# A change to a kernel

A Trainium2 kernel in Tile. Each change is traced through the code before it is run; then its result is given, and at the end why.

## The inputs

From the reference program:

~~~python
D_MODEL = 1024
BATCH = 1
SEQ = 1024
DEPTH = 2
DEC_BATCH = 8
DEC_SEQ = 1
PAST_LEN = 1024
PAGE_SIZE = 128
N_MIXERS = 2
N_A = (DEPTH + 1) // 2
N_B = DEPTH // 2
D_RNN = D_MODEL
LRU_BLOCKS = 4
LRU_BW = D_RNN // LRU_BLOCKS
LRU_C = 8.0
CONV_W = 4
N_HEADS = 16
N_KV = 4
GROUP = N_HEADS // N_KV
HEAD_DIM = 64
Q_DIM = N_HEADS * HEAD_DIM
KV_DIM = N_KV * HEAD_DIM
QKV_DIM = Q_DIM + 2 * KV_DIM
WINDOW = 128
BLOCK = WINDOW
D_FF = 4 * D_MODEL
RMS_EPS = 1e-6
NEG_INF = -1e30
kernel_name = "hybrid_rglru_swa_sink_decoder_step"
_drawn_inputs = setup_inputs
def setup_inputs(seed: int = 0) -> dict:
    key = jax.random.key(seed)
    ks = jax.random.split(key, 24)
    f32 = jnp.float32
    w_buf = min(WINDOW, PAST_LEN)
    def nrm(k, shape, scale):
        return jax.random.normal(k, shape, f32) * scale
    u = jax.random.uniform(ks[15], (N_A, D_RNN), f32, minval=0.9, maxval=0.999)
    a_base = u ** (1.0 / LRU_C)
    lam = jnp.log(a_base) - jnp.log1p(-a_base)
    return {
        "x_prompt": nrm(ks[0], (BATCH, SEQ, D_MODEL), 1.0),
        "x_sample": nrm(ks[1], (DEC_BATCH, DEC_SEQ, D_MODEL), 1.0),
        "state_rglru_h": nrm(ks[2], (N_A, DEC_BATCH, D_RNN), 0.5),
        "state_rglru_conv": nrm(ks[3], (N_A, DEC_BATCH, CONV_W - 1, D_RNN), 1.0),
        "cache_swa_k": nrm(ks[4], (N_B, DEC_BATCH, w_buf, N_KV, HEAD_DIM), 1.0),
        "cache_swa_v": nrm(ks[5], (N_B, DEC_BATCH, w_buf, N_KV, HEAD_DIM), 1.0),
        "norm_mix_g": 1.0 + nrm(ks[6], (DEPTH, D_MODEL), 0.02),
        "norm_mlp_g": 1.0 + nrm(ks[7], (DEPTH, D_MODEL), 0.02),
        "lru_w_in": nrm(ks[8], (N_A, D_MODEL, 2 * D_RNN), D_MODEL ** -0.5),
        "lru_conv_w": nrm(ks[9], (N_A, CONV_W, D_RNN), CONV_W ** -0.5),
        "lru_conv_b": nrm(ks[10], (N_A, D_RNN), 0.01),
        "lru_w_a": nrm(ks[11], (N_A, LRU_BLOCKS, LRU_BW, LRU_BW), LRU_BW ** -0.5),
        "lru_b_a": nrm(ks[12], (N_A, D_RNN), 0.01),
        "lru_w_x": nrm(ks[13], (N_A, LRU_BLOCKS, LRU_BW, LRU_BW), LRU_BW ** -0.5),
        "lru_b_x": nrm(ks[14], (N_A, D_RNN), 0.01),
        "lru_lambda": lam,
        "lru_w_out": nrm(ks[16], (N_A, D_RNN, D_MODEL), D_RNN ** -0.5),
        "attn_w_qkv": nrm(ks[17], (N_B, D_MODEL, QKV_DIM), D_MODEL ** -0.5),
        "attn_q_norm": 1.0 + nrm(ks[18], (N_B, HEAD_DIM), 0.02),
        "attn_k_norm": 1.0 + nrm(ks[19], (N_B, HEAD_DIM), 0.02),
        "attn_sinks": nrm(ks[20], (N_B, N_HEADS), 0.5),
        "attn_w_out": nrm(ks[21], (N_B, Q_DIM, D_MODEL), Q_DIM ** -0.5),
        "mlp_w_up": nrm(ks[22], (DEPTH, D_MODEL, D_FF), D_MODEL ** -0.5),
        "mlp_w_down": nrm(ks[23], (DEPTH, D_FF, D_MODEL), 0.7 * D_FF ** -0.5),
    }
def setup_inputs(seed=0):
    import zlib
    import numpy as np
    out = dict(_drawn_inputs(seed))
    spreads = {}
    factors = {'norm_mlp_g': 2.911,
     'lru_b_a': 25.613,
     'lru_b_x': 8.0,
     'attn_q_norm': 45.392,
     'attn_k_norm': 7.856,
     'attn_sinks': 200.0}
    for name, (base, spread) in spreads.items():
        noise = np.random.default_rng([zlib.crc32(name.encode()), seed]).standard_normal(out[name].shape)
        drawn = base * np.exp(spread * noise) if base else spread * noise
        out[name] = __import__('jax').numpy.asarray(drawn.astype(out[name].dtype))
    for name, factor in factors.items():
        out[name] = (out[name] * factor).astype(out[name].dtype)
    return out
~~~

## The kernel

This version passes the check below. Parts that the changes do not touch are left out, as marked.

~~~python
import math
from contextlib import ExitStack
import numpy as np
import concourse.bass as bass
import concourse.tile as tile
from concourse import mybir
from concourse._compat import with_exitstack
F32 = mybir.dt.float32
F32R = mybir.dt.float32r
AF = mybir.ActivationFunctionType
ALU = mybir.AluOpType
PSUM = bass.MemoryType.PSUM
P = 128
D = 1024
M8 = D // P
SEQ = 1024
NS = 8
T = SEQ + NS
CH = T // 3
NCH = 3
DFF = 4096
NB = SEQ // P
HALF = T // 2
NCK = 5
NSP = [14, 15]
CHUNKS = [[range(3 * c, min(3 * c + 3, 14)) for c in range(NCK)],
          [[14, 0, 1]] + [range(3 * c - 1, 3 * c + 2) for c in range(1, NCK)]]
KEPT = [None, 14]
RQ = 2 * P * 3
QT = T // 4
KCOLS = [slice(c * CH, (c + 1) * CH) for c in range(NCH)]
QCOLS = [slice(0, 3 * P), slice(3 * P, 6 * P), slice(6 * P, T)]
NPAIR = DFF // (2 * P)
EPS = 1e-6
MASKED = 256.0 * 1e30
SLOPES = [2.0 ** (-8.0 * (h + 1) / 16.0) for h in range(16)]
HEAD_PERM = [((2 * (t // 4) + u) * 4 + t % 4) for t in range(8) for u in range(2)]
VEC = {}
# ... lines 39 to 47 left out
NVEC = _off
C_DIST, C_ID, C_BLK = 0, 256, 384
NCONST = 512
LRU = [(s[0], int(s[1])) for s in (
    "c1 c0 x4 g0 c2 c3 r0 c4 x5 s0 g1 c5 r1 x7 x6 s1 g2 r2 s2 c7 o5 c6 o0 o1 o3 g3 r3 s3 o6 o2 o4 o7").split()]
@with_exitstack
def trunk(ctx: ExitStack, tc: tile.TileContext, I, O):
    nc = tc.nc
    pe, act, dve, pool, sp = nc.tensor, nc.scalar, nc.vector, nc.gpsimd, nc.sync
    cp = ctx.enter_context(tc.tile_pool(name="cp", bufs=1))
    ap = ctx.enter_context(tc.tile_pool(name="ap", bufs=33))
    wp = ctx.enter_context(tc.tile_pool(name="wp", bufs=12))
    rp = ctx.enter_context(tc.tile_pool(name="rp", bufs=2))
# ... lines 61 to 65 left out
    def swap_banks(name):
        open_banks.close()
        psum["pool"] = open_banks.enter_context(tc.tile_pool(name=name, bufs=8, space=PSUM, reuse_waits="tile"))
    swap_banks("p0")
    def swap_small(name, bufs, width=CH):
        open_small.close()
        small["kind"] = name[0]
        small["width"] = width
        small["pool"] = open_small.enter_context(tc.tile_pool(name=name, bufs=bufs, reuse_waits="tile"))
    swap_small("s0", 9)
    cnt = [0]
    def nm(s):
        cnt[0] += 1
        return f"{s}{cnt[0]}"
    def A(s="a"):
        return ap.tile([P, T], F32, tag="A", name=nm(s))
    def W(s="w"):
        return wp.tile([P, T], F32, tag="W", name=nm(s))
    def S(s="s", n=CH):
        t = small["pool"].tile([P, small["width"]], F32, tag="S", name=nm(s))
        return t if n == small["width"] else t[:, :n]
    BANKS = {"N": 1, "P": 3, "S": 2, "T": 1, "O": 1}
    ring = ["P", "P", "P", "S", "S", "T", "O"]
    turn = [0]
    def B(tag=None):
        if tag is None:
            tag = ring[turn[0] % len(ring)]
            turn[0] += 1
        return psum["pool"].tile([P, 512], F32, tag=tag, bufs=BANKS[tag], name=nm("b" + tag))
    def DB(tag):
        return psum["pool"].tile([P, 1024], F32, tag="D" + tag, bufs=2 if tag == "G" else 1, name=nm("bD"))
    def quarters(x):
        return x.rearrange("p (b c) -> p b c", b=2)
    def inner(d):
        return quarters(d)[:, :, 0:QT]
    def r_(x):
        return x.bitcast(F32R)
    def cs(c):
        return c if isinstance(c, slice) else slice(c * CH, (c + 1) * CH)
    con = cp.tile([P, NCONST], F32, name="con")
    ones = cp.tile([P, P], F32, name="ones")
    pool.memset(ones, 1.0 / D)
    vec = cp.tile([P, NVEC], F32, name="vec")
    aux = cp.tile([P, CH], F32, name="aux")
# ... lines 110 to 113 left out
    def V(n, m=0):
        o, _ = VEC[n]
        return vec[:, o + m:o + m + 1]
    def VV(n):
        o, w = VEC[n]
        return vec[:, o:o + w]
    eps = V("eps")
    raws = []
    def fetch(n):
        while len(raws) < min(n, len(units)):
# ... lines 124 to 127 left out
            if not direct:
                raws.append(small["pool"].tile([P, RQ], F32, tag="Q", name=nm("raw")))
            elif name[:2] == "ds" and j >= 2:
                raws.append(A("raw"))
            else:
                raws.append(rp.tile([P, D], F32, tag="R", name=nm("raw")))
# ... lines 134 to 141 left out
    def split_unit(raw, alloc, eng, parts=1):
        hi, lo = alloc("wh"), alloc("wl")
        for q in range(parts):
            sl = slice(q * D // parts, (q + 1) * D // parts)
            act.copy(r_(hi[:, sl]), raw[:, sl])
            eng.tensor_tensor(r_(lo[:, sl]), raw[:, sl], hi[:, sl], ALU.subtract)
        return hi, lo
    units = []
    loaded = {}
    def add_units(name, src, n, alloc=lambda j: W):
        for j in range(n):
            units.append((name, j, src[j], alloc(j)))
# ... lines 154 to 171 left out
    index = {(n, j): k for k, (n, j, _, _) in enumerate(units)}
    nloaded = [0]
    def ensure(k):
        while nloaded[0] <= min(k, len(units) - 1):
            n, j, _, alloc = units[nloaded[0]]
            fetch(nloaded[0] + (4 if n[:2] == "dn" else 2))
            if alloc is None:
                loaded[(n, j)] = raws[nloaded[0]]
            else:
                loaded[(n, j)] = split_unit(raws[nloaded[0]], alloc, dve, 2 if nloaded[0] < 4 else 1)
            nloaded[0] += 1
    def unit(n, j, ahead=2):
        k = index[(n, j)]
        for _ in range(ahead):
            if k + 1 < len(units) and units[k + 1][3] is not None:
                k += 1
        ensure(k)
        return loaded.pop((n, j))
    def passes(w, x):
        (wh, wl), (xh, xl) = w, x
        return ((wh, xh), (wh, xl), (wl, xh))
    def mm_steps(outs, w, xs, chunks, col=lambda k: k * P, ks=None):
        nk = len(xs)
        for k in ks or range(nk):
            for a, (wt, xt) in enumerate(passes(w if isinstance(w, tuple) else w[k], xs[k])):
                for o, c in zip(outs, chunks):
                    last["mm"] = pe.matmul(o, lhsT=r_(wt[:, col(k):col(k) + P]), rhs=r_(xt[:, cs(c)]),
                                           start=(k == 0 and a == 0), stop=(k == nk - 1 and a == 2)).ins
            yield
    def run(steps):
        for _ in steps:
            pass
    def mm_group(*args, **kw):
        run(mm_steps(*args, **kw))
    def banks3(tag=None):
        return [B(tag)[:, :CH] for _ in range(NCH)]
    def proj(w, xs, **kw):
        for c in range(NCH):
            o = B()[:, :CH]
            mm_group([o], w, xs, [c], **kw)
            yield c, o
    last = {}
    def proj_many(ws, xs, evac, cols):
        for c in range(NCH):
            for i, w in enumerate(ws):
                sl = cols[i][c]
                o = B()[:, :sl.stop - sl.start]
                mm_group([o], w, xs, [sl])
                evac(i, c, o)
    def split_act_dve(hi, lo, src, sl, eng=dve):
        act.copy(r_(hi[:, sl]), src)
        eng.tensor_tensor(r_(lo[:, sl]), src, hi[:, sl], ALU.subtract)
    def block_sums(ps, s, w):
        hi, lo = S("shi"), S("slo")
        act.copy(r_(hi), s)
        dve.tensor_tensor(r_(lo), s, hi, ALU.subtract)
        pe.matmul(ps, lhsT=r_(w), rhs=r_(hi), start=True, stop=False)
        pe.matmul(ps, lhsT=r_(w), rhs=r_(lo), start=False, stop=True)
    class SumSq:
        def __init__(self, eng=dve):
            self.eng = eng
            self.last = None
            self.parts = []
        def add(self, x, m):
            s = S("sq")
            sq = act.activation(s, x, AF.Square).ins
            if m in (0, M8 - 1) or (m == M8 // 2 and self.eng is not dve):
                self.parts.append(s)
            else:
                eng = self.eng if m < M8 // 2 else dve
                self.last = eng.tensor_tensor(self.parts[-1], self.parts[-1], s, ALU.add).ins
            return sq, self.last
        def total(self, ps):
            s = self.parts[0]
            for x in self.parts[1:]:
                dve.tensor_tensor(s, s, x, ALU.add)
            block_sums(ps, s, ones)
    def rstd_m2(ps, out=None):
        r0, q = S("r0"), S("q")
        act.activation(q, ps, AF.Ln, bias=eps)
        act.activation(r0, q, AF.Exp, scale=-0.5)
        last["rstd"] = act.activation(q, r0, AF.Square).ins
        dve.scalar_tensor_tensor(q, ps, eps, q, ALU.add, ALU.mult)
        out = r0 if out is None else out
        dve.scalar_tensor_tensor(out, q, -3.0, r0, ALU.add, ALU.mult)
        return out
    def token_factors(ssq, out=None):
        ps = B("N")[:, :CH]
        with tc.high_priority():
            ssq.total(ps)
            return rstd_m2(ps, out)
    def norm_chunk(ssq, xs, gname, hs, c, engs=(dve, dve)):
        r = token_factors(ssq)
        for m in range(M8):
            t = S("t")
            dve.scalar_tensor_tensor(t, xs[m][:, cs(c)], V(gname, m), r, ALU.mult, ALU.mult)
            split_act_dve(hs[m][0], hs[m][1], t, cs(c), engs[m % 2])
    def pin_tables():
        tc.keep_in_program_order(act.preload_act_table_set("natural_log_exp_and_others"))
    def down_steps(w, srcs, xs, gname, hs, before=None, after=None, col=lambda m, k: k * P, early=0):
        for c in range(NCH):
            ssq = SumSq() if gname else None
# ... lines 274 to 290 left out
            if gname:
                norm_chunk(ssq, xs, gname, hs, c)
    def entry_steps(w, srcs, xs, gname, r, spill, before, after, early=(), grow=None):
        stats = []
        for c in range(NCH):
# ... lines 296 to 326 left out
    def factors(stat, ps):
        ssq, out = stat
        ssq.total(ps[:, :CH])
        rstd_m2(ps[:, :CH], out)
    def out_proj(name, srcs, xsrc, gname, r, spill, **kw):
        xs, ws = [], []
        def grow(n):
            while len(xs) < n:
                xs.append(A("x"))
                sp.dma_start(xs[-1], xsrc[len(xs) - 1])
        def need(n, x=True):
            while len(ws) < n:
                ws.append(unit(name, len(ws), 0))
            if x:
                grow(n)
        rs["tok"] = xs
        return xs, need, grow, entry_steps(lambda m: ws[m], srcs, xs, gname, r, spill, grow=grow, **kw)
    H0, H1 = slice(0, HALF), slice(HALF, T)
    def op_of(src, alloc, n):
        t = alloc("op")
        act.copy(r_(t[:, 0:n]), src)
        dve.tensor_tensor(r_(t[:, n:2 * n]), src, t[:, 0:n], ALU.subtract)
        return t[:, 0:n], t[:, n:2 * n]
    def op_at(hi, lo):
        act.copy(r_(hi), lo)
        dve.tensor_tensor(r_(lo), lo, hi, ALU.subtract)
        return hi, lo
    class TokenOps:
        def __init__(self, xs):
            self.pairs = [(xs[2 * j], xs[2 * j + 1]) for j in range(4)]
            self.ops = {n: [] for n in ("B11", "B21", "T3", "T2", "T1", "T4", "B22")}
        def make(self, name, js=range(4)):
            for j in js:
                self.ops[name].append(getattr(self, name)(*self.pairs[j], j))
        def early(self, m):
            j = m // 2
            if m < 4:
                self.make("B11", [m])
            if m >= 6:
                self.make("B21", (2 * m - 12, 2 * m - 11))
            e, o = self.pairs[j]
            if m % 2 == 0:
                dve.tensor_tensor(e[:, H0], e[:, H1], e[:, H0], ALU.subtract)
            else:
                dve.tensor_tensor(e[:, H1], o[:, H1], e[:, H1], ALU.subtract)
        def B11(self, e, o, j):
            return op_of(e[:, H0], A, HALF)
        def B21(self, e, o, j):
            return op_of(o[:, H0], A, HALF)
        def B22(self, e, o, j):
            return op_of(o[:, H1], A, HALF)
        def T3(self, e, o, j):
            return op_of(e[:, H1], A, HALF)
        def T2(self, e, o, j):
            dve.tensor_tensor(e[:, H1], o[:, H1], e[:, H0], ALU.subtract)
            return op_of(e[:, H1], A, HALF)
        def T1(self, e, o, j):
            return op_of(e[:, H0], A if j else W, HALF)
        def T4(self, e, o, j):
            dve.tensor_tensor(o[:, H0], o[:, H0], e[:, H1], ALU.subtract)
            return op_of(o[:, H0], A, HALF)
    BY = {1: ("A11", "B11"), 2: ("A12", "B21"), 3: ("S4", "B22"), 4: ("A22", "T4"),
          5: ("S1", "T1"), 6: ("S2", "T2"), 7: ("S3", "T3")}
    LOOK = 4
    ORDER = (1, 2, 6, 7, 5, 4, 3)
    FINAL = (1, 2, 6, 7, 5, 3, 4)
    LASTS = (("up", NPAIR - 1), ("dn", 4 * NCK - 1))
    SOON = (8, 9, 10, 11, 12, 13, 15)
    PROG = [("up", q, i) for q in (0, 1) for i in (1, 2)] + [("up", q, i) for i in (3, 7, 6, 5, 4) for q in (0, 1)]
    PROG += [("up", q, i) for q in range(2, NPAIR) for i in (FINAL if ("up", q) in LASTS else ORDER)]
    NUP = len(PROG)
    PROG += [("dn", b, i) for b in range(4 * NCK) for i in (FINAL if ("dn", b) in LASTS else ORDER)]
    SUMS = {"S1": ("A21", "A22", ALU.add), "S2": ("S1", "A11", ALU.subtract),
            "S3": ("A11", "A21", ALU.subtract), "S4": ("A12", "S2", ALU.subtract)}
    class PairWeights:
        def __init__(self, layer):
            self.layer = layer
            self.builds = []
            for key in dict.fromkeys((kind, q) for kind, q, _ in PROG):
                names = ["A11", "A12", "+S1", "+S2", "+S3", "S2", "+S4", "A22", "S3", "S1", "S4"]
                if key in (("up", 0), ("up", 1)):
                    names = ["A11", "A12", "+S1", "+S2", "+S3", "+S4", "A22", "S4", "S3", "S2", "S1"]
                self.builds += [(key, n) for n in names]
            self.src = {}
            self.ops = {}
            self.n = 0
# ... lines 413 to 430 left out
        def build(self, upto):
            while self.n < min(upto, len(self.builds)):
                key, name = self.builds[self.n]
                if name[0] == "+":
                    self.source(key, name[1:])
                else:
                    x = self.source(key, name)
                    self.ops[key, name] = op_of(x, W, self.src[key]["w"])
                self.n += 1
        def take(self, n):
            kind, q, i = PROG[n]
            k = (kind, q), BY[i][0]
            self.build(self.builds.index(k) + 1)
            return self.ops.pop(k)
        def look(self, n):
            kind, q, i = PROG[n]
            if n < 2 * len(ORDER):
                upto = self.builds.index(((kind, q), BY[i][0])) + 1 + LOOK
            else:
                upto = self.builds.index(((kind, q), "A11")) + SOON[ORDER.index(i)]
            self.build(upto)
    def product(d, first, w, xs):
        n = len(xs)
        for j, (xh, xl) in enumerate(xs):
            for a, (wt, xt) in enumerate(((w[0], xh), (w[0], xl), (w[1], xh))):
                for b in range(2):
                    ins = pe.matmul(d[:, 512 * b:512 * b + QT], lhsT=r_(wt[:, j * P:j * P + P]),
                                    rhs=r_(xt[:, QT * b:QT * b + QT]),
                                    start=first and j == 0 and a == 0, stop=j == n - 1 and a == 2,
                                    skip_group_check=not first).ins
        return ins
    def ahead_of_up(tok, pw, m):
        if 1 <= m <= 3:
            pw.build((0, 2, 7, 11)[m])
        tok.early(m)
    def load(src, n):
        t = A("tl")
        pool.dma_start(t[:, n:2 * n], src)
        return t[:, 0:n], t[:, n:2 * n]
    PLACE = {n: slice(k * HALF, (k + 1) * HALF) for k, n in enumerate(("B11", "T3", "B21", "B22", "T1", "T2", "T4"))}
    class Ahead:
        def __init__(self, layer):
            self.sums = hsum[layer]
            self.chunks = CHUNKS[layer]
            self.left = {c: [(BY[i][1], p) for i in ORDER for p in ks if p != KEPT[layer]] for c, ks in enumerate(self.chunks)}
            self.count = {c: len(x) for c, x in self.left.items()}
            self.ops = {c: {n: [] for n in PLACE} for c in range(NCK)}
            self.raw = []
        def fetch(self, c, upto, step):
            done = self.count[c] - len(self.left[c])
            for _ in range(max(0, min(upto - done, len(self.left[c])))):
                name, p = self.left[c].pop(0)
                self.raw.append((step, c, name, load(self.sums[p][:, PLACE[name]], HALF)))
        def split(self, step):
            with tc.issue_after(last["copy"]):
                while self.raw and self.raw[0][0] <= step - 4:
                    _, c, name, t = self.raw.pop(0)
                    self.ops[c][name].append(op_at(*t))
    def sums_of(e, o, to):
        t = small["pool"].tile([P, T], F32, tag="U", name=nm("ts"))
        def put(k, x):
            act.dma_start(to[:, k * HALF:k * HALF + x.shape[1]], x)
# ... lines 493 to 503 left out
    def sums_kept(e, o, ops):
        t = small["pool"].tile([P, T], F32, tag="U", name=nm("ts"))
        def put(name, src):
            ops[name].append(op_of(src, A, HALF))
# ... lines 508 to 526 left out
        hs, raw = [], []
# ... lines 528 to 530 left out
        def last_tile(k):
            lo, hi = A("hdl"), A("hdh")
            pool.dma_start(lo, hid[layer][k])
            return hi, lo
# ... lines 535 to 618 left out
    def attention(hs):
        qg = cp.tile([P, 1], F32, name="qg")
        kg = cp.tile([P, 1], F32, name="kg")
        nsink = cp.tile([P, 16], F32, name="nsink")
        nsink_row = cp.tile([P, 1], F32, name="nsink_row")
# ... lines 624 to 631 left out
        den = [cp.tile([P, 4], F32, name=f"den{i}") for i in range(4)]
        fac = [cp.tile([P, 4 * NB], F32, name=f"fac{i}") for i in range(4)]
        fq = cp.tile([P, 2 * NB], F32, name="fq")
        halves = blk[:, 0:P:P // 2]
        def take_out(o):
            s, x = S("sq"), S("x")
            act.activation(s, o, AF.Square)
            act.copy(x, o)
            return s, x
        def qk_norm(sx, gcol):
            s, x = sx
            st = B("N")[:, :CH]
            pe.matmul(st, lhsT=blk, rhs=s, start=True, stop=True)
            r = rstd_m2(st)
            dve.scalar_tensor_tensor(x, x, gcol, r, ALU.mult, ALU.mult)
            return x
        kst = {}
        qs = {}
        lower, upper = slice(0, P // 2), slice(P // 2, P)
        def parts(x):
            hi = S("hi")
            act.copy(r_(hi), x)
            dve.tensor_tensor(r_(x), x, hi, ALU.subtract)
            return hi, x
        def factors_of(y, x, st, q):
            act.activation(q, st, AF.Ln, bias=eps)
            act.activation(y, q, AF.Exp, scale=-0.5)
            act.activation(q, y, AF.Square)
            dve.scalar_tensor_tensor(q, st, eps, q, ALU.add, ALU.mult)
            dve.scalar_tensor_tensor(y, q, -3.0, y, ALU.add, ALU.mult)
            dve.scalar_tensor_tensor(x, st, eps, y, ALU.add, ALU.mult)
        def q_take(t, c, ps):
# ... lines 664 to 672 left out
            if c == 2:
                for u in range(2):
                    h = slice(64 * u, 64 * u + 64)
                    dve.tensor_copy(qblk[h, :, p, u, i], ps[h, SEQ - sl.start:T - sl.start])
            for u, (own, other) in enumerate(((lower, upper), (upper, lower))):
                sp.dma_start(qs[t][u][own, sl], hi[own, :])
                sp.dma_start(qs[t][u][other, sl], lo[own, :])
            return s
        stq = {}
        def q_stats(t, c, s):
# ... lines 683 to 686 left out
            for b in (6, 7, 0, 1, 2, 3, 4, 5):
                r, j = divmod(b, 4)
                with ExitStack() as x:
                    if chain:
                        x.enter_context(tc.issue_after(chain))
                    chain = pe.matmul(st[32 * j:32 * j + 32, r * P:r * P + P], lhsT=blk[:, 0:P:4], rhs=ss[b // 3][:, b % 3 * P:b % 3 * P + P],
                                      start=True, stop=True).ins
            sb = S("sts", 256)
            act.copy(sb, st[:, 0:256])
            def rest():
                for r in range(2):
                    pe.transpose(st[:, 256 + r * P:256 + r * P + P], sb[:, r * P:r * P + P], ident)
                sums = st[:, 256:512].rearrange("p (b x) -> p b x", x=32)[:, :, 0:32:16]
                y, x, q = (z.rearrange("p (b u) -> p b u", u=2) for z in (fac[t % 4][:, 0:2 * NB], fac[t % 4][:, 2 * NB:4 * NB], fq))
                factors_of(y, x, sums, q)
                done.add(("q", t))
            if t:
                late.append(rest)
            return rest
        stats0, late = [], []
        def q_evac(t, c, ps):
            s = q_take(t, c, ps)
            if c < 2:
                q_stats(t, c, s)
            else:
                stats0.append(lambda: stats0.append(q_stats(t, c, s)))
        def k_evac(p, c, sx):
# ... lines 714 to 716 left out
            if c == 2:
                o = 2 * CH
                kout = S("kout")
                pool.tensor_copy(kout[:, :P], k[:, SEQ - P - o:SEQ - o])
                sp.dma_start(O["k"][p], kout[:, :P])
                pool.tensor_copy(ks[:, p, :], k[:, SEQ - o:T - o])
            for n, x in enumerate(parts(k)):
                for u, own in enumerate((lower, upper)):
                    for half in (lower, upper):
                        sp.dma_start(kst[p][u][n][half, cs(c)], x[own, :])
        done = set()
        def proj_steps(tag, w, cols, take, evac):
            ps = [B("P")[:, :sl.stop - sl.start] for sl in cols]
            for k in range(M8):
                if k == 2 and late:
                    late.pop()()
                for a, (wt, xt) in enumerate(passes(w, hs[k])):
                    for c, sl in enumerate(cols):
                        pe.matmul(ps[c], lhsT=r_(wt[:, k * P:k * P + P]), rhs=r_(xt[:, sl]),
                                  start=(k == 0 and a == 0), stop=(k == M8 - 1 and a == 2))
                    yield
            sx = [take(c, o) for c, o in enumerate(ps)]
            yield
            for c in range(NCH):
                evac(c, sx[c])
                yield
        v_tiles = [(W("vh"), W("vl")) for _ in range(2)]
        vnew = tc.dram_tile([2, D], F32, name="vnew")
        def vblk(b, p):
            return [x[:, b * P:b * P + P] for x in v_tiles[p]]
        def v_proj():
            w = [unit("v", 0, 1), unit("v", 1, 1)]
            def mms(o, sl):
                n = 0
                for k in range(M8):
                    wh, wl = w[k // 4]
                    xh, xl = hs[k]
                    ws = slice((k % 4) * 256, (k % 4) * 256 + 256)
                    for xt, wt in ((xh, wh), (xh, wl), (xl, wh)):
                        pe.matmul(o, lhsT=r_(xt[:, sl]), rhs=r_(wt[:, ws]), start=(n == 0), stop=(n == 3 * M8 - 1))
                        n += 1
            for b2 in range(NB // 2):
                ps = B("S")
                for j in range(2):
                    b = 2 * b2 + j
                    mms(ps[:, j * 256:j * 256 + 256], slice(b * P, b * P + P))
                for p in range(2):
                    v = ps.rearrange("p (b q d) -> p b q d", b=2, q=2)[:, :, p, :]
                    if p:
                        hi, lo = [x[:, 2 * b2 * P:2 * b2 * P + 2 * P].rearrange("p (b d) -> p b d", b=2) for x in v_tiles[p]]
                    else:
                        x = v_tiles[0][b2 // 2][:, b2 % 2 * 512:b2 % 2 * 512 + 512].rearrange("p (b a d) -> p b a d", b=2, a=4)
                        hi, lo = x[:, :, 0:4:3, :], x[:, :, 1:3, :]
                        v = v.rearrange("p b (u d) -> p b u d", u=2)
                    act.copy(r_(hi), v)
                    dve.tensor_tensor(r_(lo), v, hi, ALU.subtract)
                if b2 > 1:
                    stats0.pop()()
                if b2 == 3:
                    vo = S("vo")
                    act.copy(vo[:, :256], ps[:, 256:512])
                    sp.dma_start(O["v"], vo[:, :256])
            ps = B("T")
            mms(ps[:NS, :256], slice(SEQ, T))
            vo = S("vo")
            act.copy(vo[:NS, :256], ps[:NS, :256])
            sp.dma_start(vnew.rearrange("h (n j) -> (h n) j", n=4), vo[:NS, :256])
        bias2 = A("bias")
        ses = [W("se"), W("se")]
        ses = [x[:, h * 514:h * 514 + 514].rearrange("p (u k) -> p u k", u=2) for x in ses for h in range(2)]
        outs = {}
        ohl = {}
        halfsums = [tc.dram_tile([P, 2, 2, SEQ], F32, name=f"hs{q}") for q in range(2)]
        srcs = [None] * M8
        STEPS = [(t + i, b) for t in (0, 2) for b in range(NB) for i in range(2)] + [(t, b) for t in range(4, 8) for b in range(NB)]
        WAVE = [(k, m) for k in (0, 1, 4, 2) for m in range(3)] + [(0, 3)]
        WAVE += [(5, 0), (5, 1), (5, 2), (1, 3), (3, 0), (3, 1), (3, 2), (4, 3), (2, 3), (5, 3), (3, 3)] + [(6, m) for m in range(4)]
        osm = aux[:, 2 * P:2 * P + 8 * NS].rearrange("p (t n) -> p t n", t=8)
        live = {}
        def heads(t):
            p, i = divmod(t, 4)
            return [(2 * p + u) * 4 + i for u in range(2)]
        def stage_a(j):
            t, b = STEPS[j]
            p, i = divmod(t, 4)
            se, dn, s = ses[j % 4], den[j % 4], B("S")
            hd = heads(t)
            k0 = max(b - 1, 0) * P
            n = P if b == 0 else 2 * P
            f = fac[t % 4]
            for u in range(2):
                o = (j % 2) * 512 + u * 256
                pool.tensor_scalar(bias2[:, o + 256 - n:o + 256], distM[:, 256 - n:256], f[:, 2 * NB + 2 * b + u:2 * NB + 2 * b + u + 1],
                                   0.25 * SLOPES[hd[u]], ALU.mult, ALU.mult)
            pool.tensor_copy(se[:, :, 256], nsink[:, hd[0]:hd[1] + 1:4])
            for u in range(2):
                for a, y in enumerate(kst[p][u]):
                    pe.matmul(s[:, u * 256:u * 256 + 256], lhsT=r_(qs[t][u][:, b * P:b * P + P]), rhs=r_(y[:, k0:k0 + 256]),
                              start=(a == 0), stop=(a == 1))
            for u in range(2):
                o = (j % 2) * 512 + u * 256 + 256
                dve.tensor_tensor_reduce(
                    se[:, u, 256 - n:256], s[:, u * 256:u * 256 + n], bias2[:, o - n:o],
                    scale=f[:, 2 * b + u:2 * b + u + 1], scalar=nsink[:, hd[u]:hd[u] + 1], op0=ALU.add, op1=ALU.min, accum_out=dn[:, u:u + 1])
                last["exp"] = act.activation(se[:, u, 256 - n:257], se[:, u, 256 - n:257], AF.Exp, scale=-1.0,
                                             bias=dn[:, u:u + 1], accum_out=dn[:, 2 + u:3 + u]).ins
            last["recip"] = dve.reciprocal(dn[:, 2:4], dn[:, 2:4]).ins
            for u in range(2):
                e = se[:, u, 256 - n:256]
                last["norm"] = pool.tensor_scalar(e, e, dn[:, 2 + u:3 + u], 0.0, ALU.mult, ALU.add).ins
        def stage_b(j):
            t, b = STEPS[j]
            se, pt = ses[j % 4], B("T")
            first = 1 if b == 0 else 0
            for h in range(first, 2):
                for u in range(2):
                    pe.transpose(pt[:, h * 256 + u * P:h * 256 + u * P + P], se[:, u, h * P:h * P + P], ident)
            if t < 4:
                if t % 2 == 0:
                    live["pair"] = (W("pt"), W("pt"))
                hi, lo = [x[:, 0:1024].rearrange("p (x i q) -> p x i q", x=4, i=2)[:, 2 * first:4, t % 2, :] for x in live["pair"]]
                src = pt.rearrange("p (x q) -> p x q", x=4)[:, 2 * first:4, :]
                act.copy(r_(hi), src)
                dve.tensor_tensor(r_(lo), src, hi, ALU.subtract)
                return
            pw = W("pt")
            hi, lo = pw[:, 0:512], pw[:, 512:1024]
            d = slice(256 * first, 512)
            act.copy(r_(hi[:, d]), pt[:, d])
            dve.tensor_tensor(r_(lo[:, d]), pt[:, d], hi[:, d], ALU.subtract)
            live["pt", j] = (hi, lo)
        def stage_pair(j):
            t, b = STEPS[j]
            op, pair = B("O"), live.pop("pair")
            first = 1 if b == 0 else 0
            for u in range(2):
                n = 0
                for h in range(first, 2):
                    k = b - 1 + h
                    v = v_tiles[0][k // 4][:, k % 4 * 256 + u * P:k % 4 * 256 + u * P + P]
                    for y in pair:
                        pe.matmul(op[:, u * 256:u * 256 + 256], lhsT=r_(v), rhs=r_(y[:, h * 512 + u * 256:h * 512 + u * 256 + 256]),
                                  start=(n == 0), stop=(n == 3 - 2 * first))
                        n += 1
            for u in range(2):
                s = ob[:, (b % 2 * 2 + u) * 256:(b % 2 * 2 + u) * 256 + 256]
                (dve.tensor_copy if u else act.copy)(s, op[:, u * 256:u * 256 + 256])
            s = ob[:, b % 2 * 512:b % 2 * 512 + 512]
            sp.dma_start(halfsums[t // 2][:, :, :, b * P:b * P + P], s.rearrange("p (u i q) -> p u i q", u=2, i=2))
        def fetch_o(t):
            srcs[t] = ohl[t] = (A("oh"), A("ol"))
            for u, own in enumerate((lower, upper)):
                sp.dma_start(ohl[t][1][own, 0:SEQ], halfsums[t // 2][own, u, t % 2, :])
        def add_o(q):
            with tc.issue_after(last["norm"]):
                for u, (own, other) in enumerate(((lower, upper), (upper, lower))):
                    pool.dma_start(halfsums[q][own, u], halfsums[q][other, u], accum_op=ALU.add)
        def stage_c(j):
            t, b = STEPS[j]
            p = t // 4
            if b == 0 and t < 6:
                outs[t] = A("o")
            elif b == 0:
                srcs[t] = ohl[t] = (A("oh"), A("ol"))
            if b % 2 == 0:
                live["o"] = B("O")
            op = live["o"]
            hi, lo = live.pop(("pt", j))
            first = 1 if b == 0 else 0
            o = op[:, (b % 2) * 256:(b % 2) * 256 + 256]
            n = 0
            for h in range(first, 2):
                vh, vl = vblk(b - 1 + h, p)
                d = slice(h * 256, h * 256 + 256)
                for x, y in ((vh, hi), (vh, lo), (vl, hi)):
                    pe.matmul(o, lhsT=r_(x), rhs=r_(y[:, d]), start=(n == 0), stop=(n == 3 * (2 - first) - 1))
                    n += 1
            if b % 2 == 1:
                dst = slice((b - 1) * P, (b + 1) * P)
                for u in range(2):
                    h = slice(64 * u, 64 * u + 64)
                    src = op[h, :].rearrange("p (b u q) -> p b u q", b=2, u=2)[:, :, u, :]
                    d = [x[h, dst].rearrange("p (b q) -> p b q", b=2) for x in ((outs[t],) if t < 6 else ohl[t])]
                    if t < 6:
                        (dve.tensor_copy if u else act.copy)(d[0], src)
                    else:
                        last["o"] = act.copy(r_(d[0]), src).ins
                        dve.tensor_tensor(r_(d[1]), src, d[0], ALU.subtract)
        kc, vc, zs = [], [], []
        def load_cache():
            z = S("z")
            sp.dma_start(z[:, 129:257], I["dist_s"])
            zs.append(z)
            for p in range(2):
                kt = A("kc")
                kv = kt[:, :D].rearrange("p (n j) -> p n j", n=NS)
                sp.dma_start(kv[:, :, 0:127], I["k_cache"][p])
                dve.tensor_copy(kv[:, :, 127], ks[:, p, :])
                sp.dma_start(O["ks"][p], kt[:, :D])
                kc.append(kv)
            for h in range(2):
                vt = A("vc")
                vv = vt[:, :D].rearrange("p (n j) -> p n j", n=4)
                for part in (slice(0, 112), slice(112, 127)):
                    sp.dma_start(vv[part], I["v_cache"][part, 4 * h:4 * h + 4, :])
                sp.dma_start(vt[127:128, :D], vnew[h:h + 1, :])
                sp.dma_start(O["vs"][h], vt[:, :D])
                vc.append(vv)
        def samples():
# ... lines 926 to 929 left out
            dd = cp.tile([P, 5], F32, name="dd")
# ... lines 931 to 969 left out
            for t in range(8):
                p, i = divmod(t, 4)
                for u in range(2):
                    h = slice(64 * u, 64 * u + 64)
                    dve.tensor_copy(osm[h, t, :], sv[h, :, p, u, i])
        with tc.issue_after(last["copy"]):
            wk, wq = unit("k", 0, 1), unit("q", 0, 1)
        proj_many([wk, wq], hs, lambda i, c, o: q_evac(0, c, o) if i else k_evac(0, c, take_out(o)), (KCOLS, QCOLS))
        v_proj()
        def filler():
            for t in range(1, 8):
                if t == 4:
                    yield from proj_steps(("k", 1), unit("k", 1, 1), KCOLS, lambda c, o: take_out(o), lambda *a: k_evac(1, *a))
                yield from proj_steps(("q", t), unit("q", t, 1 if t < 7 else 0), QCOLS, lambda *a, t=t: q_take(t, *a),
                                      lambda *a, t=t: q_stats(t, *a))
            late.pop()()
        def split_o(t, sl):
            if t < 4:
                hi, lo = [x[:, sl] for x in ohl[t]]
                with tc.issue_after(last["exp"]), tc.issue_after(last["recip"]):
                    act.copy(r_(hi), lo)
                    dve.tensor_tensor(r_(lo), lo, hi, ALU.subtract)
                return
            if t not in ohl:
                srcs[t] = ohl[t] = (A("oh"), A("ol"))
            split_act_dve(ohl[t][0], ohl[t][1], outs[t][:, sl], sl)
        def between(m, c):
            if c < 0 or (m, c) == (4, 0):
                need(m + 1, False)
            if m > 4 and c == 0:
                need(min(m + 2, M8))
            if (m, c) == (6, 0):
                load_cache()
            if (m, c) == (0, 1):
                side.append(samples())
            if (m, c) == (0, 2):
                for t in range(8):
                    split_act_dve(ohl[t][0], ohl[t][1], osm[:, t, :], slice(SEQ, T))
        side = []
        fill = filler()
        def take(n):
            for _ in range(n):
                next(fill, None)
        NJ = 8 * NB
        WHEN = (44, 47, 49, 54, 60)
        FETCH, SPLIT = (33, 34, 41, 46), (49, 52, 46, 50)
        CHUNK = (cs(0), cs(1), slice(2 * CH, SEQ))
        ADD = (22, 36)
        AHEAD, T0, T1, TF, J0 = 2, 32, 5, 3.6, 52
        ob = A("ob")
        take(T0)
        for j in range(AHEAD):
            stage_a(j)
            take(T1)
        for j in range(NJ):
            if j + AHEAD < NJ:
                while ("q", STEPS[j + AHEAD][0]) not in done:
                    take(1)
                stage_a(j + AHEAD)
            if j == J0:
                run(fill)
                xs, need, grow, fill = out_proj("wo1", srcs, spill, "g_mlp1", None, spill1, before=between, after=ahead(1), early=WAVE)
            if j in FETCH:
                fetch_o(FETCH.index(j))
            if j in ADD:
                add_o(ADD.index(j))
            if 37 <= j < 43:
                split_o((j + 1) % 2, CHUNK[(j - 37) // 2])
            if j in SPLIT:
                split_o(SPLIT.index(j) + 2, cs(0))
            if j in WHEN:
                ensure(index["wo1", WHEN.index(j)])
            if j == J0 + 5:
                grow(2)
            if J0 + 4 <= j < J0 + 6:
                split_o(j - J0 - 2, slice(CH, SEQ))
            n = int((j + 1) * TF) - int(j * TF) if j < J0 else 3 if j < J0 + 8 else 4
            if j < 32 and j % 2:
                stage_b(j)
                take(n)
                continue
            take(n // 2)
            if 0 < j <= 32:
                stage_pair(j - 2)
            stage_b(j)
            if j < J0 + 8:
                take(n - n // 2)
            stage_c(j - 1) if j > 32 else None
            if j >= J0 + 8:
                take(n - n // 2)
        take(4)
        stage_c(NJ - 1)
        for t in range(4, 6):
            with tc.issue_after(last["o"]):
                split_o(t, slice(CH, SEQ))
        more = True
        while more:
            with ExitStack() as s:
                if "smp" in last:
                    s.enter_context(tc.issue_after(last["smp"]))
                more = next(fill, fill) is not fill
            with tc.issue_after(last["mm"]):
                for s in side:
                    next(s, None)
# ... lines 1074 to 1081 left out
    def queue(eng, op, *a, **kw):
        with ExitStack() as s:
            if eng in order:
                s.enter_context(tc.issue_after(order[eng]))
            order[eng] = op(*a, **kw).ins
    def put_x(eng, ms, c):
        for m in ms:
            queue(eng, eng.dma_start, xs[m][:, cs(c)], I["xT"][m][:, cs(c)])
    def put_w(q):
        queue(sp, sp.dma_start, raws[q // 2][:, 512 * (q % 2):512 * (q % 2) + 512], I["w_first"][q])
    put_x(act, (1, 2, 3), 0)
    put_x(sp, (0,), 0)
    put_w(0)
    put_w(1)
    put_x(sp, (4,), 0)
    put_w(2)
    put_w(3)
    with tc.issue_after(order[sp]):
        fetch(4)
    for c in (1, 2):
        put_x(sp, range(M8), c)
    order.pop(act)
    pin_tables()
    act.copy(r_(ones), ones)
    hs = [(A("hh"), A("hl")) for _ in range(M8)]
    gw = 4 * M8
    dve.tensor_scalar(vec[:, :gw], vec[:, :gw], -0.5, None, ALU.mult)
    sp8 = cp.tile([P, M8], F32, name="sp8")
    nsp8 = cp.tile([P, M8], F32, name="nsp8")
# ... lines 1111 to 1116 left out
    dve.reciprocal(with_z, with_z)
    with tc.issue_after(order[pool]):
        pool.tensor_tensor(with_z, with_z, with_e, ALU.mult)
    pool.tensor_tensor(with_e, with_z, with_z, ALU.mult)
# ... lines 1121 to 1130 left out
    def tokens(c, ms):
        for m in ms:
            x, (hi, lo), g = xs[m][:, cs(c)], hs[m], V("g_mix0", m)
            queue(act, act.activation, r_(hi[:, cs(c)]), x, AF.Copy, scale=g)
            queue(dve, dve.scalar_tensor_tensor, r_(lo[:, cs(c)]), x, g, hi[:, cs(c)], ALU.mult, ALU.subtract)
    def squares(c):
        ssq = SumSq()
        with tc.issue_after(order[act]), tc.issue_after(order[dve]):
            for m in range(M8):
                sq, add = ssq.add(xs[m][:, cs(c)], m)
                order[act], order[dve] = sq, add or order[dve]
        return ssq
    def factor(ssq, c):
        with tc.issue_after(last["mm"]):
            token_factors(ssq, rx[:, cs(c)])
    queue(sp, sp.dma_start, con, I["con"])
    cst = cp.tile([P, M8, 3, NS], F32, name="cst")
    pre = aux[:, 2 * P:2 * P + M8 * NS].rearrange("p (m n) -> p m n", m=M8)
    tap = S("tap")[:, :M8 * NS].rearrange("p (m n) -> p m n", m=M8)
    queue(sp, sp.dma_start, cst, I["conv_state"])
    h0 = cp.tile([P, M8, NS], F32, name="h0")
    queue(sp, sp.dma_start, h0, I["h_state"])
    sp.dma_start(O["conv"][:, :, 3:19].rearrange("p m (k n) -> p m k n", k=2), cst[:, :, 1:3, :])
    for k in range(3):
        wk = VV(f"cw{k}").unsqueeze(2).broadcast_to([P, M8, NS])
# ... lines 1156 to 1161 left out
    IN_W = (2, 3, 5, 6, 7)
    def conv_evac(m, c, o):
        if c == 0:
            xrc[m] = (A("xr"), (W if m in IN_W else A)("xc"))
        xr, xc = xrc[m]
        with tc.high_priority():
            last["xr", m] = dve.tensor_tensor(xr[:, cs(c)], o, rx[:, cs(c)], ALU.mult).ins
        act.activation(xc[:, cs(c)], xr[:, cs(c)], AF.Identity, scale=V("cw3", m), bias=V("cb", m))
    def conv(m):
        xr, xc = xrc.pop(m)
        with tc.issue_after(last["xr", m if m < 6 else 6]):
            for d, w in ((1, "cw2"), (2, "cw1"), (3, "cw0")):
                dve.scalar_tensor_tensor(xc[:, d:SEQ], xr[:, 0:SEQ - d], V(w, m), xc[:, d:SEQ], ALU.mult, ALU.add)
            dve.tensor_tensor(xc[:, SEQ:T], xc[:, SEQ:T], pre[:, m, :], ALU.add)
        pool.dma_start(O["conv"][:, m, 19:27], xr[:, SEQ:T])
        pool.dma_start(O["conv"][:, m, 0:3], xr[:, SEQ - 3:SEQ])
        hi, lo = A("xch"), A("xcl")
        split_act_dve(hi, lo, xc, slice(0, T))
        xcs[m] = (hi, lo)
        ys[m] = xc
    def xr_stage(m):
        for c, o in proj(unit("in", 8 + m, 3), hs):
            conv_evac(m, c, o)
    def xr_first():
        wf = [tuple(W("w") for _ in range(2)) for _ in range(2)]
        first = [wf[k // 4] for k in range(M8)]
        at = [lambda k, u=u: k // 2 % 2 * 512 + u * 256 + k % 2 * P for u in range(2)]
# ... lines 1189 to 1191 left out
        for q in range(4):
            tokens(0, (2 * q,))
            sl = slice(512 * (q % 2), 512 * (q % 2) + 512)
            hi, lo = wf[q // 2]
            queue(act, act.copy, r_(hi[:, sl]), raws[q // 2][:, sl])
            queue(dve, dve.tensor_tensor, r_(lo[:, sl]), raws[q // 2][:, sl], hi[:, sl], ALU.subtract)
            tokens(0, (2 * q + 1,))
            for k in (2 * q, 2 * q + 1):
                for u in range(2):
                    mm_group([pair[u]], first, hs, [0], ks=(k,), col=at[u])
        with tc.issue_after(order[act]), tc.issue_after(order[dve]):
            ws += [unit("in", 8 + m, 3 - m) for m in (2, 3)]
# ... lines 1204 to 1206 left out
        def flush():
            for x in [x for x in pending if x[1] <= ready[0]]:
                pending.remove(x)
                conv_evac(*x)
        def group(m, c, ssq=None):
            o = B()[:, :CH]
            for k, _ in enumerate(mm_steps([o], ws[m], hs, [c], **({"col": at[m]} if m < 2 else {}))):
                if k == 3 and ssq:
                    ready[0] += 1
                    factor(ssq, ready[0])
                    flush()
            pending.append((m, c, o))
            flush()
# ... lines 1220 to 1235 left out
    def gates(kb):
        w = unit("gate", kb, 3)
        xk = [xcs.pop(2 * kb), xcs.pop(2 * kb + 1)]
        for mm in range(2):
            for g, b in ((1, "bx"), (0, "ba")):
                ri = A("ri")
                for c, o in proj(w, xk, col=lambda k: k * 512 + g * 256 + mm * P):
                    with tc.high_priority():
                        last["gate"] = act.activation(ri[:, cs(c)], o, AF.Sigmoid, bias=V(b, 2 * kb + mm)).ins
                if g:
                    dve.tensor_tensor(ri, ri, ys[2 * kb + mm], ALU.mult)
                rr[2 * kb + mm, g] = ri
# ... lines 1248 to 1262 left out
    def scans(kb):
        for m in (2 * kb, 2 * kb + 1):
            r, i, t = rr.pop((m, 0)), rr.pop((m, 1)), ys[m]
            with tc.issue_after(last["xr", 6 if kb else 5]):
                dve.tensor_tensor(i, t, i, ALU.mult)
            dve.tensor_tensor_scan(t[:, :SEQ], r[:, :SEQ], i[:, :SEQ], 0.0, ALU.mult, ALU.add)
            pool.tensor_tensor(t[:, SEQ:T], r[:, SEQ:T], h0[:, m, :], ALU.mult)
            pool.tensor_tensor(t[:, SEQ:T], t[:, SEQ:T], i[:, SEQ:T], ALU.add)
            pool.dma_start(O["h"][:, m, :], t[:, SEQ - 1:T])
    gos = {}
    def gate_out(m):
        y = ys.pop(m)
        for c, o in proj(unit("in", m, 3 if ("o", m) != LRU[-1] else 0), hs):
            g = S("g")
            dve.tensor_tensor(g, o, rx[:, cs(c)], ALU.mult)
            act.activation(g, g, AF.Gelu_apprx_tanh)
            dve.tensor_tensor(y[:, cs(c)], y[:, cs(c)], g, ALU.mult)
        hi, lo = A("goh"), A("gol")
        split_act_dve(hi, lo, y, slice(0, T))
        gos[m] = (hi, lo)
# ... lines 1283 to 1291 left out
    def ahead(layer):
        pw = rs[layer] = PairWeights(layer)
        def f(m):
            if m == 0:
                rs["tok"] = TokenOps(rs["tok"])
            ahead_of_up(rs["tok"], pw, m)
        return f
    def mlp(layer, r, spill, gnext, after):
        swap_banks(f"pu{layer}")
        return mlp_products(layer, rs.pop("tok"), rs.pop(layer), r, None, spill, gnext, after)
# ... lines 1302 to 1304 left out
    def keep(m, c):
        act.dma_start(spill[m][:, cs(c)], xd[m][:, cs(c)])
    hs = mlp(0, r0, spill0, "g_mix1", keep)
    attention(hs)
    def store(m, c):
        sp.dma_start(O["y"][m][:, cs(c)], xd[m][:, cs(c)])
    mlp(1, rs["r1"], spill1, None, store)
_OUT_SHAPES = {
# ... lines 1313 to 1320 left out
def _constants():
    con = np.zeros((P, NCONST), np.float32)
    qi = np.arange(P)[:, None]
    si = np.arange(2 * P)[None, :]
    dist = qi + P - si
    con[:, C_DIST:C_DIST + 256] = np.where((dist >= 0) & (dist < P), dist, MASKED)
    con[:, C_ID:C_ID + P] = np.eye(P)
    h = np.arange(P) // 64
    con[:, C_BLK:C_BLK + P] = (h[:, None] == h[None, :]) / 64.0
    dist_s = np.ascontiguousarray(np.broadcast_to((127 - np.arange(P)).astype(np.float32), (P, P)))
    return con, dist_s
def _mtiles(w):
    k, n = w.shape
    return w.reshape(k // P, P, n // P, P).transpose(2, 1, 0, 3).reshape(n // P, P, k)
def _pair_blocks(w):
    k, n = w.shape
    t = w.reshape(k // 256, 2, P, n // 256, 2, P).transpose(3, 4, 1, 2, 0, 5).reshape(n // 256, 2, 2, P, 2 * k // 4)
    xy = np.stack([np.stack([t[:, 1, 0], t[:, 0, 0]], 2), np.stack([t[:, 0, 1], t[:, 1, 1]], 2)], 1)
    return xy.reshape(n // P, P, k)
def _down_units(w, chunks):
    out = []
    pairs = w.reshape(NPAIR, 2 * P, -1)
    for ks in chunks:
        b = _pair_blocks(np.concatenate([pairs[k] for k in ks]))
        out.append(np.concatenate([b, np.zeros((len(b), P, D - b.shape[2]), b.dtype)], 2))
    rest = w[2 * P * sum(len(c) for c in chunks):]
    return np.concatenate(out + [rest.reshape(len(rest) // P, P, D)])
def _layout(a):
# ... lines 1349 to 1365 left out
    def put(n, v):
        o, w = VEC[n]
        vec[:, o:o + w] = v
# ... lines 1369 to 1379 left out
    put("qg", np.tile(f("attn_q_norm")[0], 2)[:, None])
    put("kg", np.tile(f("attn_k_norm")[0], 2)[:, None])
# ... lines 1382 to 1395 left out
def _build(arrays):
    import concourse.bacc as bacc
    nc = bacc.Bacc("TRN2", target_bir_lowering=False, num_devices=1)
    I = {n: nc.dram_tensor(n, a.shape, mybir.dt.from_np(a.dtype), kind="ExternalInput").ap() for n, a in arrays.items()}
    O = {n: nc.dram_tensor("o_" + n, s, F32, kind="ExternalOutput").ap() for n, s in _OUT_SHAPES.items()}
    with tile.TileContext(nc) as tc:
        trunk(tc, I, O)
    return nc
# ... lines 1404 to 1424 left out
~~~

## The check

Each version is built for the chip and then run in the instruction-level simulator with its race detector on. The run must end, and the outputs must be finite and agree with the reference within bounds. A version can fail by a data race, a semaphore race, a deadlock, NaN or inf, wrong values, a read of memory that it has not written, or a refusal by the build. The simulator fills memory that was never written with NaN and refuses most reads of bytes that still belong to an earlier tile. Tile gives a tile its slot at its first write; tiles of one tag take their slots in the order in which the code first writes them, while other ready work may be reordered; a deadlock over slots is found when the kernel is built. The race detector takes semaphore waits and drains, with what follows from them, as order. Queue order serves between TensorE's matmuls and transposes, except in the row-tile case below; on another engine it does not order a compute instruction's write after an earlier compute instruction's read, whatever the distance. It also counts as data races, when nothing orders them, two engines on one PSUM bank and 32-partition quadrant, reads included; two matmuls from different row tiles of one tiling mode into one bank and quadrant; and two Pool instructions in which different Q7 cores both read or both write the same 16 partitions, the cores being counted from each operand's start partition. A wait on an engine's compute instruction covers its earlier compute instructions. Most reads of SBUF or PSUM bytes last written under another tensor's name are refused, padding included.

## Change 1, to the kernel above

~~~diff
--- before.py
+++ after.py
@@ -786,7 +786,7 @@
         ses = [x[:, h * 514:h * 514 + 514].rearrange("p (u k) -> p u k", u=2) for x in ses for h in range(2)]
         outs = {}
         ohl = {}
-        halfsums = [tc.dram_tile([P, 2, 2, SEQ], F32, name=f"hs{q}") for q in range(2)]
+        early = [tc.dram_tile([P, 2, SEQ], F32, name=f"ho{q}") for q in range(2)]
         srcs = [None] * M8
         STEPS = [(t + i, b) for t in (0, 2) for b in range(NB) for i in range(2)] + [(t, b) for t in range(4, 8) for b in range(NB)]
         WAVE = [(k, m) for k in (0, 1, 4, 2) for m in range(3)] + [(0, 3)]
@@ -858,19 +858,16 @@
                         pe.matmul(op[:, u * 256:u * 256 + 256], lhsT=r_(v), rhs=r_(y[:, h * 512 + u * 256:h * 512 + u * 256 + 256]),
                                   start=(n == 0), stop=(n == 3 - 2 * first))
                         n += 1
-            for u in range(2):
-                s = ob[:, (b % 2 * 2 + u) * 256:(b % 2 * 2 + u) * 256 + 256]
-                (dve.tensor_copy if u else act.copy)(s, op[:, u * 256:u * 256 + 256])
-            s = ob[:, b % 2 * 512:b % 2 * 512 + 512]
-            sp.dma_start(halfsums[t // 2][:, :, :, b * P:b * P + P], s.rearrange("p (u i q) -> p u i q", u=2, i=2))
+            s = ob[:, b % 4 * 256:b % 4 * 256 + 256]
+            z = oz[:, b % 2 * 512:b % 2 * 512 + 512]
+            act.copy(z, op)
+            for u, (own, other) in enumerate(((lower, upper), (upper, lower))):
+                x = slice(u * 256, u * 256 + 256)
+                dve.tensor_tensor(s[own, :], op[own, x], z[other, x], ALU.add)
+            sp.dma_start(early[t // 2][:, :, b * P:b * P + P], s.rearrange("p (i q) -> p i q", i=2))
         def fetch_o(t):
             srcs[t] = ohl[t] = (A("oh"), A("ol"))
-            for u, own in enumerate((lower, upper)):
-                sp.dma_start(ohl[t][1][own, 0:SEQ], halfsums[t // 2][own, u, t % 2, :])
-        def add_o(q):
-            with tc.issue_after(last["norm"]):
-                for u, (own, other) in enumerate(((lower, upper), (upper, lower))):
-                    pool.dma_start(halfsums[q][own, u], halfsums[q][other, u], accum_op=ALU.add)
+            sp.dma_start(ohl[t][1][:, 0:SEQ], early[t // 2][:, t % 2, :])
         def stage_c(j):
             t, b = STEPS[j]
             p = t // 4
@@ -1014,11 +1011,12 @@
         WHEN = (44, 47, 49, 54, 60)
         FETCH, SPLIT = (33, 34, 41, 46), (49, 52, 46, 50)
         CHUNK = (cs(0), cs(1), slice(2 * CH, SEQ))
-        ADD = (22, 36)
-        AHEAD, T0, T1, TF, J0 = 2, 32, 5, 3.6, 52
-        ob = A("ob")
+        AHEAD, T0, T1, TF, J0 = 2, 25, 8, 3.6, 52
+        ob, oz = A("ob"), A("oz")
         take(T0)
         for j in range(AHEAD):
+            while ("q", STEPS[j][0]) not in done:
+                take(1)
             stage_a(j)
             take(T1)
         for j in range(NJ):
@@ -1031,8 +1029,6 @@
                 xs, need, grow, fill = out_proj("wo1", srcs, spill, "g_mlp1", None, spill1, before=between, after=ahead(1), early=WAVE)
             if j in FETCH:
                 fetch_o(FETCH.index(j))
-            if j in ADD:
-                add_o(ADD.index(j))
             if 37 <= j < 43:
                 split_o((j + 1) % 2, CHUNK[(j - 37) // 2])
             if j in SPLIT:
~~~

### Trace

1. Hunks in order.
 - Hunk 1: the DRAM tiles `halfsums` [P,2,2,SEQ] become `early` [P,2,SEQ], two of them, named ho0 and ho1.
 - Hunk 2: in `stage_pair` the two copies out of bank "O" become one `act.copy(z, op)` and two DVE adds into `s`. The store goes to `early`. `fetch_o` becomes one DMA. `add_o` goes.
 - Hunk 3: `ADD` goes, T0 goes 32 to 25, T1 goes 5 to 8, a second A tile `oz` appears, and a `while` loop precedes the first `stage_a` calls.
 - Hunk 4: the calls of `add_o` go.

2. Which halves must be added? In `v_proj`, for p=0, `x` is viewed as (b, a=4, d=64), with `hi` at a=0,3 and `lo` at a=1,2. A key block k has 256 columns in `v_tiles[0][k // 4]`. The lhsT for u=0 is columns 0..127, which is hi(u0) then lo(u0). For u=1 it is columns 128..255, which is lo(u1) then hi(u1). So for u=0 partitions 0-63 of `op` hold the hi product and 64-127 the lo product, and for u=1 the reverse. The output of u=0 belongs on the lower half and that of u=1 on the upper.

3. Do the new adds form that? For u=0: `s[lower, :] = op[lower, 0:256] + z[upper, 0:256]`. For u=1: `s[upper, :] = op[upper, 256:512] + z[lower, 256:512]`. Both are own plus other over the same 256 columns (i, q). The removed accumulate DMA had `halfsums[q][own, u]` gain `halfsums[q][other, u]`, the same sum. Values agree in fp32.

4. Is all of `op` written before `act.copy(z, op)` reads 512 columns? At b=0, `first`=1 and only h=1 runs, with two matmuls per u: n=0 starts and n=1 stops, as 3 - 2*1 = 1. Each writes 256 columns and 128 partitions, so both u cover 512. At b=3 there are four matmuls per u, stop at n=3. The start of u=1 clears written-bits in the bank, but group u=0 is already complete. Nothing is unwritten.

5. Are the new operands legal? `dve.tensor_tensor` takes one input from PSUM starting at partition 0 (or 64), one from SBUF starting at 64 (or 0), and writes SBUF.
 - The Trainium skill, VectorE page, limits the back end's refusal of differing start partitions to SBUF inputs, and its hang condition needs two SBUF tensor inputs in different quadrants. Here there is one SBUF input, so neither applies.
 - There is one PSUM input, within the limit of one.
 - Output partitions equal those of `op`'s half, 64 rows starting at 0 or 64. ACT reads PSUM and writes a full 128-partition SBUF slice.

6. Can ACT and DVE meet in bank "O"? Both DVE adds read `z`, which `act.copy` writes, so each waits for ACT's completion and reads `op` only afterwards. The pair on DVE is one engine. Formerly ACT and DVE read the same bank on disjoint columns, kept apart by bank tracking. The next `B("O")`, with one buffer, needs the release of this tile, which follows both DVE reads. No collision.

7. Reuse of `s` and `z`. `z` alternates on b%2 in 512-column halves: b=0 columns 0-511, b=1 columns 512-1023, b=2 back at 0. ACT's write at b=2 must follow DVE's reads at b=0; Tile tracks this on the same tile and waits. `s` turns over four slots of 256: b=4 rewrites what the DMA of b=0 read, again tracked. Both stay under T=1032.

8. Shapes of the DMAs. The store is `early[t // 2][:, :, b * P:b * P + P]`, [P,2,128], from `s` viewed as (i=2, q=128). The calls are `stage_pair(j - 2)` for even j from 2 to 32, so steps 0, 2, .., 30: t=0 for b=0..7, then t=2 for b=0..7. Index t//2 is 0 or 1. `fetch_o` reads `early[t // 2][:, t % 2, :]`, [P,1024], into `[:, 0:SEQ]`.
 - Tile 0 is complete at j=16 and tile 1 at j=32. The fetches stand at j=33, 34 (t=0,1), 41 and 46 (t=2,3), all later. The tracked DRAM tile supplies the wait on the stores.
 - The i order follows `t % 2` in `stage_b`'s layout (x, i, q), so i is the head tile. Right.

9. What left with `add_o`? Its `issue_after(last["norm"])` only placed the Pool DMAs. `last["norm"]` is still set and unread in the printed lines. No other printed line names `halfsums`. The name `early` in `attention` meets only the keyword `early=WAVE`, which is no variable read.

10. The `while` loop: does it end? For j=0, ("q",0) is needed. `q_evac` at c=2 queues a lambda; `v_proj` pops it at b2=2, which appends the returned `rest`, and b2=3 pops and runs `rest`, which adds ("q",0). So no take.
 - For j=1, ("q",1): a projection is 24+1+3 = 28 takes. Its `rest` enters `late` at take 28 and runs at k=2 of the next projection, take 35. Takes so far are 25+8 = 33, so two more follow and the loop ends. `take(8)` gives 43, against 32+10 = 42 before.
 - Is the first `stage_a(0)` too early at take 25? It needs `qs[0]`, `kst[0]` and `fac[0]`, all produced by `proj_many` and `v_proj`. Its W tiles `ses` are now first written before q2's successor weights instead of after. With v 4, ses 2 and units q1, q2, q3 at 6, that is 12 W tiles; q1's pair frees when its matmuls end, and those wait on no newer W tile. No cycle.

11. Does `oz` exhaust the 33 A slots? Parts of `q_take` and `k_evac`, with the tiles of `qs` and `kst`, are left out; the total cannot be formed exactly. Taking two A tiles per `qs[t]` and four per `kst[p]`: `hs` 16, bias, ob, oz 3.
 - Near j=12: kst 4, qs 0..3 8, total 31.
 - Near j=26: kst 8, qs 2..3 4, qs 4 2, total 33, which fits.
 - q5's take falls near (165-43)/3.6, j about 34, after `stage_a(31)` at j=29 has ended the use of qs 2 and 3. `oz` dies with `stage_pair(30)` at j=32, before `fetch_o` writes at j=33.
 - Should it be one tile more, would a cycle follow? A q4 write would wait for the release of qs 2, 3, ob or oz. Their last users, steps up to 31, read q2, q3, kst[0] and v, not q4, and can be scheduled meanwhile. It would cost time only.

12. Space: `ap` has a fixed 33 slots and DRAM tiles shrink, so SBUF does not grow.

13. Weighing. No fault is met. The riskiest new access is the cross-half read `z[other, x]` beside `op[own, x]` by DVE. It is closed by the single SBUF input (step 5) and by the dependency through `act.copy(z, op)` (step 6). What remains is the slot count in step 11, which rests partly on lines left out. The forecast is a pass.

Verdict before the run: it passes the check (chance of passing: 86 in 100).

### Result

The version passed the check.

## Why change 1 passed

A near version was refused by the build:

~~~text
AssertionError: tensor_tensor: in0 and in1 cannot both be in PSUM; an instruction reads at most one non-scalar input from PSUM (copy one to SBUF first)
  line 1394, in _build: trunk(tc, I, O)
  line 1300, in trunk: attention(hs)
  line 1045, in attention: stage_pair(j - 2)
  line 864, in stage_pair: dve.tensor_tensor(s[own, :], x[own, :], x[other, :], ALU.add)
~~~

From that version to this one:

~~~diff
--- before.py
+++ after.py
@@ -860,7 +860,9 @@
                         n += 1
             s = ob[:, b % 4 * 256:b % 4 * 256 + 256]
+            z = oz[:, b % 2 * 512:b % 2 * 512 + 512]
+            act.copy(z, op)
             for u, (own, other) in enumerate(((lower, upper), (upper, lower))):
-                x = op[:, u * 256:u * 256 + 256]
-                dve.tensor_tensor(s[own, :], x[own, :], x[other, :], ALU.add)
+                x = slice(u * 256, u * 256 + 256)
+                dve.tensor_tensor(s[own, :], op[own, x], z[other, x], ALU.add)
             sp.dma_start(early[t // 2][:, :, b * P:b * P + P], s.rearrange("p (i q) -> p i q", i=2))
         def fetch_o(t):
@@ -1010,8 +1012,10 @@
         FETCH, SPLIT = (33, 34, 41, 46), (49, 52, 46, 50)
         CHUNK = (cs(0), cs(1), slice(2 * CH, SEQ))
-        AHEAD, T0, T1, TF, J0 = 2, 32, 5, 3.6, 52
-        ob = A("ob")
+        AHEAD, T0, T1, TF, J0 = 2, 25, 8, 3.6, 52
+        ob, oz = A("ob"), A("oz")
         take(T0)
         for j in range(AHEAD):
+            while ("q", STEPS[j][0]) not in done:
+                take(1)
             stage_a(j)
             take(T1)
~~~

The riskiest line is `dve.tensor_tensor(s[own, :], op[own, x], z[other, x], ALU.add)`. It has to fold the two halves of bank "O" with an instruction that may take only one tensor from PSUM.

The near version passed `x[own, :]` and `x[other, :]`, both views of `op`, and the builder refused it: "in0 and in1 cannot both be in PSUM". The message states the rule. The Trainium skill's PSUM page gives the hazard behind it: on trn2 the second PSUM input of a VectorE instruction reads as zeros, with no error. So the half sum would be lost.

Here `act.copy(z, op)` moves the bank into `oz`, which leaves one PSUM and one SBUF input. The differing start partitions are then outside the VectorE page's two-SBUF-input hang condition. Both adds read `z`, so they follow the ACT read of the same bank.

The sum is the one `add_o` made: own half plus other half over the same 256 columns. Each block is stored once, and both `early` tiles are complete at j=32, before the first fetch at j=33.

The shorter lead is covered by the added `while`. The `rest` for ("q", 1) runs at take 35, but only 25 + 8 = 33 takes precede `stage_a(1)`. Two more are taken before `fac[1]` is read.

The trace in hindsight. The forecast was right. Step 5 decided it: one PSUM input and one SBUF input. Step 6 added the order in bank "O".

Step 10 is false in one place: "`ses` are now first written before q2's successor weights instead of after". That holds for the first tile only. `ses[2]` and `ses[3]` lie in the second, first written by `stage_a(2)` after take 43, while the q3 weights come at take 29 in both versions. Its W sum of 12 also leaves out the two `W("pt")` tiles of a pair.

Step 11 rested on left-out lines for the tiles of `qs` and `kst`, and guessed that one tile more would only cost time. The pass settles that the 33 A slots and the W slots build without a cycle.

To carry over. When a fold through DRAM is replaced by a VectorE add of two parts of one PSUM bank, check that only one tensor input is still in PSUM, and that the copy supplying the other is ordered with the remaining PSUM read. If the lead before the first reader is shortened as well, recount the takes against the producer.
